# A change to a kernel

A Trainium2 kernel in raw Bass. Each change is traced through the code before it is run; then its result is given, and at the end why.

## The inputs

From the reference program:

~~~python
D_MODEL = 1024
BATCH = 1
SEQ = 128
DEPTH = 2
DEC_BATCH = 1
DEC_SEQ = 256
PAST_LEN = 128
GRID_W = 64
EPS = 1e-6
MLA_HEADS = 16
Q_RANK = 384
KV_RANK = 128
NOPE_DIM = 64
ROPE_DIM = 32
V_DIM = 64
ROPE_THETA = 10000.0
Q_BLOCK = 128
SSD_HEADS = 16
SSD_HEAD_DIM = 64
SSD_INNER = SSD_HEADS * SSD_HEAD_DIM
SSD_GROUPS = 2
SSD_STATE = 128
SSD_CONV_W = 5
SSD_CHUNK = 128
SSD_XBC = SSD_INNER + 2 * SSD_GROUPS * SSD_STATE
CONV_CH = 1024
CONV_W = 31
PEER_HEADS = 8
PEER_DQ = 256
N_KEYS = 128
N_EXPERTS = N_KEYS * N_KEYS
PEER_TOPK = 16
PEER_BLOCK = 128
N_BRANCH = 3
OFF_CQ = 0
OFF_CKV = OFF_CQ + Q_RANK
OFF_KR = OFF_CKV + KV_RANK
OFF_Z = OFF_KR + ROPE_DIM
OFF_XBC = OFF_Z + SSD_INNER
OFF_DT = OFF_XBC + SSD_XBC
OFF_GLU = OFF_DT + 2 * SSD_HEADS
N_IN = OFF_GLU + 2 * CONV_CH
kernel_name = "hybrid_mla_ssd_conv_peer_diffusion_step"
~~~

The reference program's inputs, by name, type and shape:

~~~text
x_prompt: float32 [1, 128, 1024]
x_sample: float32 [1, 256, 1024]
c: float32 [1, 1024]
cache_ckv: float32 [1, 2, 128, 128]
cache_krope: float32 [1, 2, 128, 32]
state_ssd_fwd: float32 [1, 2, 16, 64, 128]
state_ssd_bwd: float32 [1, 2, 16, 64, 128]
c_ctx: float32 [1024]
w_mod: float32 [2, 1024, 6144]
b_mod: float32 [2, 6144]
g_norm1: float32 [2, 1024]
g_norm2: float32 [2, 1024]
w_in: float32 [2, 1024, 5184]
w_gate: float32 [2, 1024, 3072]
b_gate: float32 [2, 3072]
g_q_norm: float32 [2, 384]
w_uq: float32 [2, 384, 1536]
g_kv_norm: float32 [2, 128]
w_ukv: float32 [2, 128, 2048]
w_attn_out: float32 [2, 1024, 1024]
ssd_conv_w: float32 [2, 5, 1536]
ssd_conv_b: float32 [2, 1536]
ssd_dt_bias: float32 [2, 2, 16]
ssd_a_log: float32 [2, 2, 16]
ssd_d: float32 [2, 16]
g_ssd_norm: float32 [2, 1024]
w_ssd_out: float32 [2, 1024, 1024]
cv_dw_w: float32 [2, 31, 1024]
cv_dw_b: float32 [2, 1024]
cv_ln_g: float32 [2, 1024]
cv_ln_b: float32 [2, 1024]
w_cv_pw2: float32 [2, 1024, 1024]
w_out: float32 [2, 1024, 1024]
w_peer_q: float32 [2, 1024, 2048]
peer_keys: float32 [2, 2, 128, 128]
peer_u: float32 [2, 16384, 1024]
peer_v: float32 [2, 16384, 1024]
g_final: float32 [1024]
~~~

## The kernel

This version passes the check below. Parts that the changes do not touch are left out, as marked.

~~~python
import math
from contextlib import ExitStack
import numpy as np
import concourse.bass as bass
from concourse import mybir
ALU = mybir.AluOpType
ACT = mybir.ActivationFunctionType
AX = mybir.AxisListType
F32 = mybir.dt.float32
U32 = mybir.dt.uint32
P = 128
D = 1024
KD = D // P
DEPTH = 2
T = 3
# ... lines 16 to 26 left out
SLOTS = PH * TOPK
# ... lines 28 to 33 left out
W_BR, W_OUT, W_PQ = 22, 34, 36
# ... lines 35 to 43 left out
class Groups:
    def __init__(self):
        self.names, self.by, self.banks, self.before = [], [], [], []
# ... lines 47 to 49 left out
    def add(self, name, by):
        b = self.rotation[self.turn % len(self.rotation)]
        self.turn += 1
        self.names.append(name)
        self.by.append(by)
        self.banks.append(b)
        self.before.append(self.held.get(b))
        self.held[b] = name
    def number(self, name):
        return self.index[name]
    def close(self):
# ... lines 61 to 64 left out
        for by in self.by:
            count[by] = count.get(by, 0) + 1
# ... lines 67 to 103 left out
def ssd_order():
    units = [(t, d, g) for t, d in SSD_UNITS for g in range(SG)]
    for i in range(len(units) + 1):
# ... lines 107 to 111 left out
        if i >= 1:
            u = units[i - 1]
            for m in GATES_BEFORE.get(i - 1, ()):
# ... lines 115 to 125 left out
def queries_chunk(m):
    return ("again", W_PQ + m // 4) if m < 8 else ("big", W_PQ + m // 4)
def plan():
    G = Groups()
    chunks, last = [], {}
    def use(chunk, group):
        if chunk not in last:
            chunks.append(chunk)
        last[chunk] = group
    def modulation(n, by):
        G.add(("mod", n), by)
        use(("big", W_MOD + n), ("mod", n))
    for what, i in first_norm_order():
        if what == "mod":
            modulation(i, "dve")
        else:
            G.add(("n1", *i), "act" if i[1] == 0 else "norm")
    G.add(("modT", 0), "dve")
    for m in range(KD):
        G.add(("gt", m), "act")
        use(("big", W_GLU + 2 * (m // 4)), ("gt", m))
        G.add(("a", m), "dve")
        use(("big", W_GLU + 2 * (m // 4) + 1), ("a", m))
    for t in range(T):
        G.add(("cqkv", t), "act")
        use(("big", W_CQKV), ("cqkv", t))
    for t in range(T):
        G.add(("krdt", t), "act")
        use(("small", 0), ("krdt", t))
    for m in range(XC):
        G.add(("xbc", m), "act")
        use(("big", W_XBC + m // 4), ("xbc", m))
    for h in range(2):
        for t in range(T):
            G.add(("z", h, t), "act")
            use(("big", W_Z + h), ("z", h, t))
# ... lines 162 to 169 left out
    for c in range(3):
        for t in range(T):
            G.add(("q", c, t), "act")
            use(("uq", c), ("q", c, t))
    for kt in range(4):
        for c in range(2):
            G.add(("v", kt, c), "dve")
            use(("ukv", 0), ("v", kt, c))
    for step, h in attention_order():
# ... lines 179 to 182 left out
        if step == "K":
            use(("ukv", 0), (step, h))
# ... lines 185 to 195 left out
    for step, u in ssd_order():
        if step == "MOD":
            modulation(u, "act")
        elif step == "GATE":
            G.add(("gate", 0, 0, u), "act")
            use(("big", W_BR), ("gate", 0, 0, u))
        elif step not in ("AB0", "AB1"):
            G.add((step, u), "dve")
    for n in LATE_BRANCHES:
        modulation(n, "act")
    for b, h, m in BRANCH_ORDER:
        if (b, h, m) == (1, 0, 0):
            for k in range(KD):
                G.add(("yT", k), "act")
        if (b, h) != (0, 0):
            G.add(("gate", b, h, m), "act")
            use(("big", W_BR + 4 * b + 2 * h), ("gate", b, h, m))
        G.add(("br", b, h, m), "dve")
        use(("big", W_BR + 4 * b + 2 * h + 1), ("br", b, h, m))
        if (b, h, m) in LN_AFTER:
            G.add((LN_AFTER[b, h, m], 0), "act")
    for step, i in front_order():
        if step == "OUT":
            G.add(("out", *i), "dve" if i in OUT_FIRST else "act")
            use(("big", W_OUT + i[0]), ("out", *i))
        if step == "N2":
            for c in range(2):
                G.add(("n2", i, c), "act")
        if step == "PQ0":
            G.add(("pq0", i), "act")
            use(("big", W_PQ + i), ("pq0", i))
        if step == "PS":
            G.add(("ps", 0, i), "act")
        if step == "PERM":
            G.add(("perm", 0, i), "dve")
        if step == "SPREAD":
            for c in range(2):
                for u in i:
                    G.add(("spread", 0, u, c), "act")
# ... lines 235 to 240 stand in the diff
        if step == "PERM":
            G.add(("perm", t, i), "dve")
        if step == "SPREAD":
            for c in range(2):
                for u in i:
                    G.add(("spread", t, u, c), "act")
        if step == "SCORES":
            G.add(("ps", t, i), "act")
    G.close()
    return G, chunks, last, acc
ACC = (6, 7)
BATCH = 4
NB = SLOTS // BATCH
NH = 6
SPREAD_PLACES = [0, 1, 2, 4, 3, 5]
OUT_FIRST = [(0, 0), (1, 0), (0, 1)]
OUT_LATER = [(1, 1), (0, 2), (1, 2)]
def front_order():
    for h, t in OUT_FIRST:
        yield "OUT", (h, t)
    yield "N2", 0
    yield "PQ0", 0
    yield "PS", 0
    yield "PQ0", 1
    yield "PS", 1
    yield "SPREAD", (0, 1, 2, 3)
    yield "OUT", OUT_LATER[0]
# ... lines 268 to 279 stand in the diff
    return [part] if len(part) < 4 else [part[:2], part[2:]]
def rounds_before(i):
    return sum(len(rounds(part)) for _, part in PARTS[:i])
def gather_order(t):
    out = []
    for qs in [part for x, part in PARTS if x == t]:
        turn = [(r, q) for r in range(8) for q in qs]
        out += [(*turn[(b + a) % len(turn)], a) for b in range(len(turn)) for a in range(4)]
    return out
def column(t, n):
    r, q, a = gather_order(t)[n]
    qs = next(part for x, part in PARTS if x == t and q in part)
    return 32 * qs[0] + 4 * len(qs) * r + 4 * (q - qs[0]) + a
def spreads(t):
    quads, first, last = [], [], []
    at = {}
    for n, (r, q, a) in enumerate(gather_order(t)):
        if at.get(a) is None or quads[at[a]] != (r, a):
            at[a] = len(quads)
            quads.append((r, a))
            first.append(n)
            last.append(n)
        last[at[a]] = n
    return quads, first, last
def spread_of(t):
    quads, first, last = spreads(t)
    out = []
# ... lines 307 to 320 stand in the diff
def last_batch(k, tiles=T):
    return max(n for n in range(tiles * SLOTS) if ROW_OF[n] == k) // BATCH
def use_before(own):
    return max((n for n in range(own) if ROW_OF[n] == ROW_OF[own]), default=None)
def expert_order():
    m = 0
    for t in range(T):
        quads, first, last = spreads(t)
        assert [u for u in range(len(quads)) if first[u] < BATCH] == [0, 1, 2, 3]
        placing = ["GATES", "PERM", "PLACE"]
        todo = []
        for x, part in PARTS[1:] if t == 0 else ():
            if x == t:
                todo += [("PIECE", t, part)] * PART_PIECES + [(what, t, part) for what in placing]
        own = len(todo)
        if t < T - 1:
            todo += [("SCORES", t + 1, c) for c in range(4)]
            part = next(part for x, part in PARTS if x == t + 1)
# ... lines 339 to 346 stand in the diff
        for b in range(NB):
            yield "DOTS", t, b
            us = tuple(u for u in range(len(quads)) if first[u] // BATCH == b + 1)
# ... lines 350 to 361 stand in the diff
                yield todo[done]
                done += 1
        yield "OUT", t, None
def gelu_first():
    held, placing, before = [], False, None
    for step, t, i in expert_order():
# ... lines 368 to 374 stand in the diff
        if step == "SUM":
            yield from held
            held = []
    assert not held
AHEAD = RING + 1
class Sems:
    def __init__(self, nc, names):
        self.all = {n: nc.alloc_semaphore(n) for n in names}
    def __getitem__(self, name):
        return self.all[name]
    def span(self):
        ids = [s.num for s in self.all.values()]
        assert max(ids) - min(ids) + 1 == len(ids)
        return range(min(ids), max(ids) + 1)
class Steps:
    def __init__(self, sem):
        self.sem, self.n = sem, 0
    def __call__(self, ins):
        ins.then_inc(self.sem, 1)
        self.n += 1
        return self.n
class Kernel:
    def __init__(self, nc, io):
        self.nc, self.io = nc, io
        self.G, self.chunks, self.last, self.acc_before = plan()
        self.extra = self.chunks.index(("big", W_PQ + 1))
        self.C = nc.alloc_sbuf_tensor("consts", [P, N_CONST], F32)
        self.x = nc.alloc_sbuf_tensor("x", [P, T, D], F32)
        self.hT = nc.alloc_sbuf_tensor("hT", [P, KD, TOK], F32)
        self.hn = nc.alloc_sbuf_tensor("hn", [P, T, D], F32)
        self.vec = nc.alloc_sbuf_tensor("vec", [P, N_VEC], F32)
        self.row = nc.alloc_sbuf_tensor("row", [P, N_ROW], F32)
        self.st = nc.alloc_sbuf_tensor("st", [P, 64], F32)
        self.pool_n = 30300
        self.ring0 = RING * CHUNK
# ... lines 410 to 422 left out
        self.S = Sems(nc, NAMES + [f"weights_landed{i}" for i in range(RING)] + [f"sums_landed{i}" for i in range(SUMS)])
# ... lines 424 to 437 left out
    def place(self, chunk):
        n = self.chunks.index(chunk)
        beside = n == self.extra or (self.layer and n == RING)
# ... lines 441 to 446 left out
    def load_weights(self, sp, l, upto):
        io = self.io
        while self.loaded < min(upto, len(self.chunks)):
            n = self.loaded
            kind, i = self.chunks[n]
            if n == self.extra:
                self.loaded += 1
                continue
            r = self.turn(n)
            if r >= RING:
                old = next(i for i in range(n) if i != self.extra and self.turn(i) == r - RING)
                sp.wait_ge(self.S["psum_full"], self.G.number(self.last[self.chunks[old]]) + 1)
# ... lines 459 to 464 left out
            self.loaded += 1
    def load_extra(self, sp, l):
        s = self.place(self.chunks[self.extra])
        src = self.io["w_big"][bass.ds(l, 1), self.chunks[self.extra][1]].rearrange("a p n -> p (a n)")
        sp.dma_start(self.arena[:, s:s + CHUNK], src).then_inc(self.S["extra_weights_landed"], 16)
    def load_ahead(self, sp, l):
        for n in range(AHEAD):
            assert self.chunks[n] == ("big", W_MOD + n)
            src = self.io["w_big"][bass.ds(l, 1), W_MOD + n].rearrange("a p n -> p (a n)")
            sp.dma_start(self.arena[:, n * CHUNK:(n + 1) * CHUNK], src).then_inc(self.ahead[n], 16)
    def wait_weights(self, pe, chunk):
        n = self.chunks.index(chunk)
        if self.layer and n < AHEAD:
            pe.wait_ge(self.ahead[n], 16)
            return
        if n == self.extra:
            pe.wait_ge(self.S["extra_weights_landed"], 16)
        else:
            r = self.turn(n)
            ahead = len(range(r % RING, AHEAD, RING)) if self.layer else 0
            pe.wait_ge(self.S[f"weights_landed{r % RING}"], 16 * (r // RING + 1 - ahead))
    def bank(self, name):
        return self.ps[self.G.bank(name)]
    def wait_bank(self, pe, name):
        assert self.G.names[self.pe_at] == name, (self.G.names[self.pe_at], name)
        self.pe_at += 1
        old = self.G.reused(name)
        if old is not None:
            self.wait_taken(pe, old)
    def wait_taken(self, eng, name):
        by, n = self.G.taken(name)
        eng.wait_ge(self.S[by + "_took"], n)
    def wait_full(self, eng, name):
        eng.wait_ge(self.S["psum_full"], self.G.number(name) + 1)
    def full(self, ins):
        ins.then_inc(self.S["psum_full"], 1)
    def took(self, ins, name):
        by, n = self.G.taken(name)
# ... lines 503 to 509 stand in the diff
         "y_ready", "yn_ready", "uc_ready", "sq_ready", "ln_std", "ln_ready", "uT_ready", "merged", "x_added",
         "soft_in", "soft_exp", "x_out", "routed", "dot_done", "gelu_done", "z_ready", "v_done", "spread_ready", "acc_taken", "pads",
         "ctx_loads", "c_landed", "silu_c", "skip_ready", "extra_weights_landed", "norm_rows", "gate_loads", "early_open", "rstd_ready", "mod_done",
         "bias_landed", "mod_biased", "lat_var", "dta_ready", "key_loads", "sums_inverse", "weights_normal", "part_sums", "sums_stored", "decays_in", "gates_ready", "squares"]
def modulate_and_norm(K, l):
    nc, S, io = K.nc, K.S, K.io
    rows = K.at(CHUNK, FIRST * 512)
    brow = K.at(CHUNK + 2048, FIRST * 512)
    grow = K.at(CHUNK + 4096, D)
    sq = K.at(CHUNK + 5120, D)
    mcol = K.at(CHUNK + 6144, 2 * KD, 2)
    steps = Steps(S["dve_step"])
    K.dve_steps = steps
    with nc.Block() as block:
        @block.sync
        def _(sp):
            if l:
                K.loaded = AHEAD
            else:
                sp.dma_start(K.cT.rearrange("p a b -> p (a b)"), io["c_rows"]).then_inc(S["c_landed"], 16)
                K.load_weights(sp, l, 1)
                sp.dma_start(K.x[:, :, :], io["x"].rearrange("(t p) n -> p t n", p=P)).then_inc(K.start, 16)
                sp.dma_start(K.C[:, :], io["consts"]).then_inc(K.consts, 16)
                K.load_weights(sp, l, 2)
            sp.dma_start(brow[0:2, :], io["mod_rows"][bass.ds(l, 1), 0:FIRST * 512].to_broadcast([2, FIRST * 512])).then_inc(S["loads"], 16)
            sp.dma_start(grow[0:2, :], io["mod_rows"][bass.ds(l, 1), 6 * D:7 * D].to_broadcast([2, D])).then_inc(S["loads"], 16)
            K.load_weights(sp, l, FIRST)
            sp.dma_start(K.vec[:, :], io["vecs"][bass.ds(l, 1)].rearrange("a p n -> p (a n)")).then_inc(S["loads2"], 16)
            sp.dma_start(K.row[:, :], io["rows"][bass.ds(l, 1), :].to_broadcast([P, N_ROW])).then_inc(S["loads2"], 16)
            K.load_weights(sp, l, FIRST + 3)
        @block.scalar
        def _(act):
            if l == 0:
                act.wait_ge(S["c_landed"], 16)
                nc.scalar.activation(K.cT, K.cT, ACT.Silu).then_inc(S["silu_c"], 1)
# ... lines 545 to 556 left out
        def _(pe):
            if l == 0:
                pe.wait_ge(S["silu_c"], 1)
            for what, i in first_norm_order():
                if what == "mod":
                    modulation_pe(K, pe, i)
                else:
                    t, c = i
                    pe.wait_ge(K.consts, 16)
                    pe.wait_ge(S["h_ready"], t + 1)
# ... lines 567 to 578 left out
        def _(dve):
# ... lines 580 to 582 left out
            for t in range(T):
                nc.vector.tensor_scalar(K.hn[:, t, :], K.x[:, t, :], K.st[:, 3 + t:4 + t], None, ALU.mult).then_inc(S["h_ready"], 1)
            dve.wait_ge(S["loads"], 32)
            for n in range(FIRST):
# ... lines 587 to 593 left out
                dve.wait_ge(S["dve_step"], k)
# ... lines 595 to 619 left out
        self.K, self.r, self.bias, self.gain = K, r, bias, gain
# ... lines 621 to 624 left out
        K = self.K
# ... lines 626 to 633 left out
        K = self.K
# ... lines 635 to 637 left out
        K = self.K
# ... lines 639 to 646 left out
        K = self.K
# ... lines 648 to 658 left out
def norm_act_stats(K, act, sq, which, before=0):
    nc, S = K.nc, K.S
# ... lines 661 to 668 left out
def norm_stats_dve(K, dve, which, before=0):
    nc, S = K.nc, K.S
# ... lines 671 to 675 left out
    dve.wait_ge(S["dve_step"], K.dve_steps(nc.vector.reciprocal(r, r)))
def norm_apply_dve(K, dve, mrow, srow, tiles):
    nc, S = K.nc, K.S
    for t in tiles:
# ... lines 680 to 682 left out
        dve.wait_ge(S["dve_step"], n)
        nc.vector.tensor_tensor(K.h2(t), K.h2(t), srow[:, c, :], ALU.add).then_inc(S["h_ready"], 1)
def norm2_act_take(K, act, tiles):
    for t in tiles:
        for c in range(2):
            name = ("n2", t, c)
            K.wait_full(act, name)
            K.took(K.nc.scalar.copy(K.hT[:, 4 * c:4 * c + 4, t * P:(t + 1) * P],
                                    K.bank(name)[:, :].rearrange("p (k n) -> p k n", k=4)), name)
def norm2_pe(K, pe, t):
    for c in range(2):
        name = ("n2", t, c)
        K.wait_bank(pe, name)
        for k in range(4):
            f = (4 * c + k) * P
            mm = K.nc.tensor.transpose(K.bank(name)[:, k * P:(k + 1) * P], K.h2(t)[:, f:f + P], K.ident)
        K.full(mm)
# ... lines 700 to 705 left out
def taps(K, dve, dst, src, wcol, bcol, width, length, m, done, ms):
    nc, S = K.nc, K.S
    before = {}
    for k in range(width):
        for j in ms:
            o, i = dst[j] if isinstance(dst, list) else dst[:, j, :], src[:, j % m, k:k + length]
            w = K.vec[:, wcol + width * j + k:wcol + width * j + k + 1]
            if k:
                dve.wait_ge(S["dve_step"], before[j])
# ... lines 715 to 737 left out
def rope(K, dve, src, dst, scratch, heads, t, done=None):
    nc, S, steps = K.nc, K.S, K.dve_steps
# ... lines 740 to 748 left out
    dve.wait_ge(S["dve_step"], n)
    n = steps(nc.vector.tensor_tensor(dst, src, cc, ALU.mult))
    dve.wait_ge(S["dve_step"], n)
# ... lines 752 to 758 left out
def project_in(K, l):
    nc, S, io = K.nc, K.S, K.io
# ... lines 761 to 768 left out
    with nc.Block() as block:
# ... lines 770 to 854 left out
        def _(dve):
# ... lines 856 to 867 left out
            dve.wait_ge(S["loads2"], 32)
# ... lines 869 to 879 left out
            dve.wait_ge(S["dve_step"], steps(nc.vector.reciprocal(st[:, 16:22], st[:, 16:22])))
# ... lines 881 to 901 left out
def attention(K, l):
    nc, S, io = K.nc, K.S, K.io
# ... lines 904 to 922 left out
    with nc.Block() as block:
# ... lines 924 to 944 left out
        def _(act):
            act.wait_ge(S["loads2"], 32)
# ... lines 947 to 1082 left out
        def _(dve):
# ... lines 1084 to 1102 left out
            for step, h in attention_order():
# ... lines 1104 to 1112 left out
                if step == "SB":
# ... lines 1114 to 1120 left out
                    dve.wait_ge(S["dve_step"], n)
# ... lines 1122 to 1135 left out
def ssd(K, l):
    nc, S, io = K.nc, K.S, K.io
# ... lines 1138 to 1167 left out
    with nc.Block() as block:
# ... lines 1169 to 1225 left out
        def _(act):
            act.wait_ge(S["dt_abs"], 1)
            nc.scalar.activation(ab, ab, ACT.Exp, scale=-1.0).then_inc(S["act_step"], 1)
            nc.scalar.activation(A, K.row[:, R_ALOG:R_ALOG + 32], ACT.Exp).then_inc(S["act_step"], 1)
            act.wait_ge(S["act_step"], 1)
# ... lines 1231 to 1256 left out
            for k in range(2 * len(units) + 1):
# ... lines 1258 to 1276 left out
                for m in GATES_BEFORE.get(i - 2, ()) if k % 2 else ():
# ... lines 1278 to 1350 left out
        def _(dve):
# ... lines 1352 to 1354 left out
            dve.wait_ge(S["dve_step"], n)
            nc.vector.scalar_tensor_tensor(out=ab, in0=raw, scalar=-1.0, in1=raw, op0=ALU.mult, op1=ALU.max).then_inc(S["dt_abs"], 1)
            n = steps(nc.vector.tensor_scalar(dt, raw, 0.0, None, ALU.max))
            dve.wait_ge(S["dve_step"], n)
            dve.wait_ge(S["dt_ln"], 1)
            n = steps(nc.vector.tensor_tensor(dt, dt, ab, ALU.add))
            dve.wait_ge(S["dve_step"], n)
            dve.wait_ge(S["act_step"], 2)
# ... lines 1363 to 1384 left out
            for step, u in ssd_order():
# ... lines 1386 to 1399 left out
                if step == "YD":
                    dve.wait_ge(S["skip_ready"], t + 1)
                    if (t, g) in y_last:
                        dve.wait_ge(S["dve_step"], y_last[(t, g)])
# ... lines 1404 to 1411 left out
                if step == "CS":
# ... lines 1413 to 1418 left out
                    else:
# ... lines 1420 to 1424 left out
                        dve.wait_ge(S["dve_step"], n)
# ... lines 1426 to 1436 left out
def branches(K, l):
    nc, S, io = K.nc, K.S, K.io
# ... lines 1439 to 1459 left out
    with nc.Block() as block:
# ... lines 1461 to 1467 left out
        def _(sp):
# ... lines 1469 to 1483 left out
            K.load_weights(sp, l, K.chunks.index(("big", W_PQ)) + 1)
        @block.scalar
        def _(act):
# ... lines 1487 to 1492 left out
            for i, (br, h, m) in enumerate(BRANCH_ORDER):
# ... lines 1494 to 1511 left out
                if LN_AFTER.get((br, h, m)) == "mu":
# ... lines 1513 to 1517 left out
                if LN_AFTER.get((br, h, m)) == "var":
# ... lines 1519 to 1557 left out
        def _(dve):
            for i, (br, h, m) in enumerate(BRANCH_ORDER):
# ... lines 1560 to 1562 left out
                if i == 4:
                    dve.wait_ge(S["stats_sqrt"], 2)
                    dve.wait_ge(S["dve_step"], steps(nc.vector.reciprocal(st[:, 27:30], st[:, 27:30])))
# ... lines 1566 to 1594 left out
                if (br, h, m) in LN_AFTER:
# ... lines 1596 to 1601 left out
                    else:
                        dve.wait_ge(S["dve_step"], steps(nc.vector.reciprocal(std, std)))
# ... lines 1604 to 1612 left out
def experts(K, l):
    nc, S, io = K.nc, K.S, K.io
# ... lines 1615 to 1619 left out
    assert last_batch(ROW_G) < G_BATCHES
# ... lines 1621 to 1643 left out
    masks = K.at(o3 + 1040, 4)
    keys = K.at(o3 + 1056, 2, P)
    spare = {0: K.at(o + 11264, 2 * D), 1: K.at(K.pool_n - 2 * D, 2 * D), ROW_C: K.at(o + 2816, 2 * D),
             ROW_G: K.at(o + 768, 2 * D), ROW_E: K.at(o + 4864, 2 * D), ROW_S: K.at(o + 9216, 2 * D)}
# ... lines 1648 to 1652 left out
    def row(k):
        if k in spare:
            return spare[k]
        a = K.place(("big", W_PQ + k // 2 - 1)) + k % 2 * 2 * D
        return K.arena[:, a:a + 2 * D]
    for n in range(T * SLOTS - BATCH, T * SLOTS) if l + 1 < DEPTH else ():
        assert ROW_OF[n] in spare or K.place(("big", W_PQ + ROW_OF[n] // 2 - 1)) >= AHEAD * CHUNK
    def landed(eng, t, n):
        own = t * SLOTS + n
        k = ROW_OF[own]
        eng.wait_ge(K.gathered[k], 16 * (l * ROW_OF.count(k) + ROW_OF[:own + 1].count(k)))
    steps = K.dve_steps
    with nc.Block() as block:
        @block.sync
        def _(sp):
            sp.dma_start(keys, io["keysT"][bass.ds(l, 1)].rearrange("a p n -> p (a n)").rearrange("p (d n) -> p d n", d=2)).then_inc(S["key_loads"], 16)
            K.load_weights(sp, l, len(K.chunks))
            sp.wait_ge(S["v_done"], G_BATCHES)
# ... lines 1671 to 1675 left out
        def _(pool):
            nc.gpsimd.memset(Z.rearrange("p a b c -> p (a b c)"), 0.0).then_inc(S["masks"], 1)
            nc.gpsimd.memset(masks, 0.0).then_inc(S["masks"], 1)
            pool.wait_ge(S["masks"], 2)
            for g in range(4):
                nc.gpsimd.memset(masks[32 * g:32 * g + 32, g:g + 1], 1.0).then_inc(S["masks"], 1)
            for t in range(T):
                for n in range(SLOTS):
# ... lines 1684 to 1686 left out
                    own = t * SLOTS + n
                    k = ROW_OF[own]
                    old = use_before(own)
                    if own in (ROW_OF.index(0), ROW_OF.index(ROW_S)):
                        K.wait_taken(pool, ("out", *OUT_LATER[-1]))
                        pool.wait_ge(S["x_added"], 3)
                    if old is None and k == ROW_G:
                        pool.wait_ge(S["x_added"], 6)
                    if old is None and k == ROW_C:
                        K.wait_full(pool, ("ps", 0, 3))
                    if old is None and 2 <= k < 6:
                        K.wait_full(pool, ("pq0", 1))
                    if old is None and 6 <= k < 10:
                        K.wait_full(pool, ("pq", 4 * (k // 2 - 3) + 3))
                    if k == ROW_E and t == T - 1:
# ... lines 1702 to 1708 left out
        def _(act):
            def take_scores(t, c):
                K.wait_full(act, ("ps", t, c))
                K.took(nc.scalar.copy(score_space(t, (c,)), K.bank(("ps", t, c))[:, :]), ("ps", t, c))
            def take_queries(c):
                K.wait_full(act, ("pq0", c))
                K.took(nc.scalar.copy(qT0[:, 4 * c:4 * c + 4, :],
                                      K.bank(("pq0", c))[:, :].rearrange("p (k n) -> p k n", k=4)), ("pq0", c))
            def take_out(i):
                K.wait_full(act, ("out", *OUT_LATER[i]))
                K.took(nc.scalar.copy(sent[:, i, :], K.bank(("out", *OUT_LATER[i]))[:, :]), ("out", *OUT_LATER[i]))
            def deviation(t):
                act.wait_ge(S["stats_sq"], 6 + t)
                nc.scalar.activation(K.h2(t), K.x[:, t, :], ACT.Square, accum_out=st[:, 32 + t:33 + t]).then_inc(S["stats_sq"], 1)
                act.wait_ge(S["stats_sq"], 7 + t)
                nc.scalar.activation(st[:, 35 + t:36 + t], st[:, 32 + t:33 + t], ACT.Sqrt, scale=1.0 / D, bias=K.eps)\
                    .then_inc(S["stats_sqrt"], 1)
            def soft(t, i):
                act.wait_ge(S["soft_in"], rounds_before(PARTS.index((t, i)) + 1))
                some = ex[:, 2 * i[0]:2 * i[-1] + 2, :]
                nc.scalar.activation(some, some, ACT.Exp).then_inc(S["soft_exp"], 1)
            def take_spread(t, us):
                before = sum(len(spreads(x)[0]) for x in range(t))
                for c in range(2):
                    for u in us:
                        if c == 0 and before + u == 0:
                            act.wait_ge(S["h_ready"], T + 1)
                        if c == 0 and before + u == 4:
                            act.wait_ge(S["h_ready"], 2 * T)
                        place, old = spread_places()[before + u]
                        if c == 0 and old:
                            act.wait_ge(S["dot_done"], old)
                        name = ("spread", t, u, c)
                        K.wait_full(act, name)
                        K.took(nc.scalar.copy(spread_h[:, SPREAD_PLACES[place], c * 512:(c + 1) * 512], K.bank(name)[:, :]), name)
            act.wait_ge(S["x_added"], 2)
            deviation(0)
            norm2_act_take(K, act, (0,))
            take_queries(0)
            take_scores(0, 0)
            take_queries(1)
            take_scores(0, 1)
            take_spread(0, (0, 1, 2, 3))
# ... lines 1752 to 1766 stand in the diff
                    K.wait_full(act, ("pq", i))
                    if i == 0:
                        act.wait_ge(S["v_done"], last_batch(ROW_E, 1) + 1)
# ... lines 1770 to 1776 stand in the diff
                        act.wait_ge(S["x_out"], t - 1)
                    take_scores(t, i)
                if step == "SPREAD":
                    take_spread(t, i)
                if step == "SUM":
                    j = t * NB + b
                    act.wait_ge(S["dot_done"], BATCH * (j + 1))
                    if j >= 2:
                        act.wait_ge(S["z_ready"], j - 1)
                    nc.scalar.activation(gel[:, j % 2, :], dots[:, j % 2, :], ACT.Gelu).then_inc(S["gelu_done"], 1)
        @block.tensor
        def _(pe):
            def scores(t, c, ready=True):
                if ready:
                    K.wait_bank(pe, ("ps", t, c))
                for j in range(4):
                    m = 4 * c + j
                    q = qT1[:, m, (t - 1) * P:t * P] if t else qT0[:, m, :]
                    mm = nc.tensor.matmul(K.bank(("ps", t, c))[:, j * P:(j + 1) * P], q, keys[:, m % 2, :], start=True, stop=True)
                K.full(mm)
            def queries(c, js):
                wt = K.weights(("big", W_PQ + c), KD, 512)
                for j in js:
                    for k in range(KD):
                        mm = nc.tensor.matmul(K.bank(("pq0", c))[:, j * P:(j + 1) * P], wt[:, k, j * P:(j + 1) * P],
                                              K.hT[:, k, 0:P], start=k == 0, stop=k == KD - 1)
                if js[-1] == 3:
                    K.full(mm)
            def out(h, t):
                w = K.weights(("big", W_OUT + h), KD, 512)
                K.wait_weights(pe, ("big", W_OUT + h))
                K.wait_bank(pe, ("out", h, t))
                for k in range(KD):
                    mm = nc.tensor.matmul(K.bank(("out", h, t))[:, :], merged[:, k, t * P:(t + 1) * P], w[:, k, :],
                                          start=k == 0, stop=k == KD - 1)
                K.full(mm)
            def permute(t, i):
                name = ("perm", t, i)
                K.wait_bank(pe, name)
                pe.wait_ge(S["perm_in"], 1 + PARTS.index((t, i)))
# ... lines 1817 to 1822 left out
                K.full(mm)
            def spread_out(t, us):
                quads = [spreads(t)[0][u] for u in us]
                assert len({a for _, a in quads}) == len(us)
                for c in range(2):
                    for u in us:
                        K.wait_bank(pe, ("spread", t, u, c))
                    for g in range(4):
                        for u, (r, a) in zip(us, quads):
                            rows, tok = slice(32 * a, 32 * a + 32), 32 * a + 4 * r + g
                            mm = nc.tensor.matmul(K.bank(("spread", t, u, c))[32 * g:32 * g + 32, :],
                                                  K.ident[rows, tok:tok + 1].to_broadcast([32, 32]),
                                                  K.h2(t)[rows, c * 512:(c + 1) * 512], start=True, stop=True)
                            if g == 3:
                                K.full(mm)
            pe.wait_ge(S["merged"], 16)
            for h, t in OUT_FIRST:
                out(h, t)
            pe.wait_ge(S["h_ready"], T + 1)
            norm2_pe(K, pe, 0)
            K.wait_taken(pe, ("n2", 0, 1))
            K.wait_weights(pe, ("big", W_PQ))
            K.wait_bank(pe, ("pq0", 0))
            queries(0, (0, 1, 2, 3))
            K.wait_bank(pe, ("ps", 0, 0))
            K.wait_bank(pe, ("pq0", 1))
            K.wait_weights(pe, ("big", W_PQ + 1))
            queries(1, (0,))
            pe.wait_ge(S["key_loads"], 16)
            K.wait_taken(pe, ("pq0", 0))
            scores(0, 0, False)
            queries(1, (1, 2, 3))
            K.wait_taken(pe, ("pq0", 1))
            scores(0, 1)
            spread_out(0, (0, 1, 2, 3))
            out(*OUT_LATER[0])
# ... lines 1859 to 1877 stand in the diff
                    if m == QUERY_ORDER[0]:
                        K.wait_taken(pe, ("n2", 2, 1))
                    wt = K.weights(queries_chunk(m), KD, 512)
                    K.wait_weights(pe, queries_chunk(m))
                    K.wait_bank(pe, ("pq", m))
                    for k in range(KD):
# ... lines 1884 to 1890 stand in the diff
                if step == "PERM":
                    permute(t, i)
                if step == "SPREAD":
                    spread_out(t, i)
                if step == "SUM":
                    j = t * NB + i
                    if i == 0:
                        if t == 0:
                            for old in K.acc_before:
                                K.wait_taken(pe, old)
                        else:
                            pe.wait_ge(S["acc_taken"], t)
                    pe.wait_ge(S["z_ready"], j + 1)
                    for c in range(2):
                        for a in range(BATCH):
                            n = BATCH * i + a
                            r = gather_order(t)[n][0]
                            rw = row(ROW_OF[t * SLOTS + n])
                            mm = nc.tensor.matmul(K.ps[ACC[c]][32 * a:32 * a + 32, :], Z[:, j % 2, a, 28 - 4 * r:60 - 4 * r],
                                                  rw[:, D + c * 512:D + (c + 1) * 512], start=i == 0, stop=i == NB - 1)
                    mm.then_inc(S["v_done"], 1)
        @block.vector
        def _(dve):
            def added(i):
                h, t = OUT_FIRST[i]
                name = ("out", h, t)
                K.wait_full(dve, name)
                if i >= 2:
                    dve.wait_ge(S["x_added"], i - 1)
                K.took(nc.vector.tensor_tensor(gated[:, i % 2, :], K.bank(name)[:, :], gt[:, min(t, 1), h * 512:(h + 1) * 512],
                                               ALU.mult), name)
                K.wait_taken(dve, name)
                xv = K.x[:, t, h * 512:(h + 1) * 512]
                nc.vector.tensor_tensor(xv, xv, gated[:, i % 2, :], ALU.add).then_inc(S["x_added"], 1)
            def added_later(i):
                h, t = OUT_LATER[i]
                K.wait_taken(dve, ("out", h, t))
                k = steps(nc.vector.tensor_tensor(sent[:, i, :], sent[:, i, :], gt[:, 1, h * 512:(h + 1) * 512], ALU.mult))
                dve.wait_ge(S["dve_step"], k)
# ... lines 1930 to 1936 left out
            def top16(src, vals, idx, ms):
                for m in ms:
                    k = steps(nc.vector.max(out=vals[:, m, 0:8], in_=src[:, m - ms[0], :]))
                dve.wait_ge(S["dve_step"], k)
# ... lines 1941 to 1943 left out
                dve.wait_ge(S["dve_step"], k)
# ... lines 1945 to 1948 left out
                dve.wait_ge(S["dve_step"], k)
# ... lines 1950 to 1952 left out
                dve.wait_ge(S["dve_step"], k)
# ... lines 1954 to 1956 left out
                dve.wait_ge(S["dve_step"], k)
            def chosen(hot, places, ids, out, heads):
# ... lines 1959 to 1964 left out
                dve.wait_ge(S["dve_step"], k)
# ... lines 1966 to 1968 left out
                dve.wait_ge(S["dve_step"], k)
                dve.wait_ge(S["dve_step"], steps(nc.vector.tensor_reduce(out[:, a:a + n], some, AX.X, ALU.add)))
            def route(t, some):
                for qs in rounds(some):
# ... lines 1973 to 1980 left out
                    dve.wait_ge(S["dve_step"], steps(nc.vector.tensor_copy(f1[:, ms, :], x1[:, ms, :])))
# ... lines 1982 to 1990 left out
                    dve.wait_ge(S["dve_step"], k)
# ... lines 1992 to 1999 left out
                    dve.wait_ge(S["dve_step"], k)
                    steps(nc.vector.tensor_copy(hf[:, a:e], hi[:, a:e]))
                    k = steps(nc.vector.tensor_copy(lf[:, a:e], lo[:, a:e]))
                    dve.wait_ge(S["dve_step"], k)
# ... lines 2004 to 2008 left out
                    dve.wait_ge(S["dve_step"], k)
                    k = steps(nc.vector.tensor_scalar(e1[:, a:e], e1[:, a:e], K.row[:, R_BASE:R_BASE + 1], None, ALU.add))
                    dve.wait_ge(S["dve_step"], k)
                    yield
            def gates(t, part):
# ... lines 2014 to 2017 left out
                dve.wait_ge(S["dve_step"], k)
                k = steps(nc.vector.reciprocal(sm[:, hs], sm[:, hs]))
                dve.wait_ge(S["dve_step"], k)
                nc.vector.tensor_tensor(ex[:, hs, :], ex[:, hs, :], sm[:, hs].unsqueeze(2).to_broadcast([P, n, TOPK]),
                                        ALU.mult).then_inc(S["perm_in"], 1)
            def permuted(t, part):
# ... lines 2024 to 2026 left out
                dve.wait_ge(S["masks"], 6)
# ... lines 2028 to 2033 left out
                dve.wait_ge(S["dve_step"], k)
                dve.sem_inc(S["routed"], 1)
                dst = gpm[:, t % 2, n:n + w, :].rearrange("p (r q a) m -> p r q a m", r=8, a=4)
                for r in range(8):
                    for q in range(e - a):
                        ins = nc.vector.tensor_tensor(dst[:, r, q], src[1][:, r, q].unsqueeze(2).to_broadcast([P, 4, 4]),
                                                      masks.unsqueeze(1).to_broadcast([P, 4, 4]), ALU.mult)
# ... lines 2041 to 2061 left out
            for step, t, i in expert_order():
# ... lines 2063 to 2073 left out
                if step == "DOTS":
                    for a in range(BATCH):
# ... lines 2076 to 2083 left out
                        U_rows = row(ROW_OF[t * SLOTS + n])[:, 0:D]
                        nc.vector.tensor_tensor_reduce(out=U_rows, in0=U_rows, in1=spread_h[:, SPREAD_PLACES[spread_places()[n_use][0]], :], scale=1.0, scalar=0.0,
                                                       op0=ALU.mult, op1=ALU.add, accum_out=dots[:, j % 2, a:a + 1]).then_inc(S["dot_done"], 1)
                if step == "SUM":
# ... lines 2088 to 2091 left out
                    else:
                        dve.wait_ge(S["masks"], 1)
                    cols = [column(t, BATCH * i + a) for a in range(BATCH)]
                    cuts = [0] + [a for a in range(1, BATCH) if cols[a] != cols[a - 1] + 5] + [BATCH]
                    for a, z in zip(cuts, cuts[1:]):
                        ins = nc.vector.tensor_tensor(
                            Z[:, j % 2, a:z, 28:32], gel[:, j % 2, a:z].unsqueeze(2).to_broadcast([P, z - a, 4]),
                            gpm[:, t % 2, cols[a]:cols[z - 1] + 1:5, :], ALU.mult)
                        if z < BATCH:
                            steps(ins)
                    ins.then_inc(S["z_ready"], 1)
                if step == "OUT":
                    dve.wait_ge(S["gate_loads"], 16)
                    dve.wait_ge(S["v_done"], (t + 1) * NB)
                    for c in range(2):
                        cs = slice(c * 512, (c + 1) * 512)
                        ins = nc.vector.tensor_tensor(tmp[:, cs], K.ps[ACC[c]][:, :], g2[:, min(t, 1), cs], ALU.mult)
                        if c:
                            ins.then_inc(S["acc_taken"], 1)
                        else:
                            k = steps(ins)
                    dve.wait_ge(S["dve_step"], k)
                    dve.wait_ge(S["acc_taken"], t + 1)
                    nc.vector.tensor_tensor(K.x[:, t, :], K.x[:, t, :], tmp, ALU.add).then_inc(S["x_out"], 1)
                    dve.wait_ge(S["x_out"], t + 1)
def spread_places():
    ends, out = [0] * NH, []
    for t in range(T):
        quads, first, last = spreads(t)
        for u in range(len(quads)):
            k = min(range(NH), key=lambda i: ends[i])
            assert ends[k] <= t * SLOTS + first[u] // BATCH * BATCH
            out.append((k, ends[k]))
            ends[k] = t * SLOTS + last[u] + 1
    return out
def trunk_kernel(nc, io):
# ... lines 2128 to 2134 stand in the diff
        ssd(K, l)
        branches(K, l)
        experts(K, l)
        assert K.loaded == len(K.chunks) and K.pe_at == len(K.G.names)
        nc.all_engine_barrier(sems_to_clear=S.span())
    final_norm(K)
def final_norm(K):
    nc, S, io = K.nc, K.S, K.io
    gf = K.at(0, D)
    sq = K.at(D, D)
    y = K.at(2 * D, T, D)
    K.dve_steps = Steps(S["dve_step"])
    with nc.Block() as block:
        @block.sync
        def _(sp):
            sp.dma_start(gf, io["g_final"].to_broadcast([P, D])).then_inc(S["loads"], 16)
            for t in range(T):
                sp.wait_ge(S["h_ready"], t + 1)
                sp.dma_start(io["y"][t * P:(t + 1) * P, :], y[:, t, :]).then_inc(S["stores"], 16)
            sp.wait_ge(S["stores"], 16 * T)
        @block.scalar
        def _(act):
            norm_act_stats(K, act, sq, 0)
        @block.vector
        def _(dve):
            norm_stats_dve(K, dve, 0)
            dve.wait_ge(S["loads"], 16)
            for t in range(T):
                nc.vector.scalar_tensor_tensor(out=y[:, t, :], in0=K.x[:, t, :], scalar=K.st[:, 3 + t:4 + t], in1=gf,
                                               op0=ALU.mult, op1=ALU.mult).then_inc(S["h_ready"], 1)
def kernel(**a):
    import concourse.bacc as _bacc
    from concourse.bass_utils import run_bass_kernel_spmd as _run
    a = {k: np.ascontiguousarray(v) for k, v in a.items()}
    L = DEPTH
# ... lines 2170 to 2244 left out
~~~

## The check

Each version is built for the chip and then run in the instruction-level simulator with its race detector on. The run must end, and the outputs must be finite and agree with the reference within bounds. A version can fail by a data race, a semaphore race, a deadlock, NaN or inf, wrong values, a read of memory that it has not written, or a refusal by the build. The simulator fills memory that was never written with NaN and refuses most reads of bytes that still belong to an earlier tile. The race detector takes semaphore waits and drains, with what follows from them, as order. Queue order serves between TensorE's matmuls and transposes, except in the row-tile case below; on another engine it does not order a compute instruction's write after an earlier compute instruction's read, whatever the distance. It also counts as data races, when nothing orders them, two engines on one PSUM bank and 32-partition quadrant, reads included; two matmuls from different row tiles of one tiling mode into one bank and quadrant; and two Pool instructions in which different Q7 cores both read or both write the same 16 partitions, the cores being counted from each operand's start partition. A wait on an engine's compute instruction covers its earlier compute instructions. Most reads of SBUF or PSUM bytes last written under another tensor's name are refused, padding included.

## Change 1, to the kernel above

~~~diff
--- before.py
+++ after.py
@@ -235,6 +235,12 @@
     acc = [G.held[b] for b in ACC]
     G.rotate(range(6))
     for step, t, i in expert_order():
+        if step == "N2":
+            for c in range(2):
+                G.add(("n2", i, c), "act")
+        if step == "PQ0" and i[1][0] == 0:
+            G.add(("pq0", i[0]), "queries")
+            use(("big", W_PQ + i[0]), ("pq0", i[0]))
         if step == "PQ":
             G.add(("pq", i), "act")
             use(queries_chunk(i), ("pq", i))
@@ -268,12 +274,6 @@
     yield "PERM", PARTS[0][1]
     for h, t in OUT_LATER[1:]:
         yield "OUT", (h, t)
-    yield "PQ0", 2
-    yield "PS", 2
-    yield "PQ0", 3
-    yield "PS", 3
-    yield "N2", 1
-    yield "N2", 2
 PARTS = [(0, (0,)), (0, (1,)), (0, (2, 3)), (1, (0, 1, 2, 3)), (2, (0, 1, 2, 3))]
 PART_PIECES = 10
 def rounds(part):
@@ -307,14 +307,17 @@
     for n, (r, q, a) in enumerate(gather_order(t)):
         out.append(max(u for u in range(len(quads)) if quads[u] == (r, a) and first[u] <= n))
     return out
-QUERIES = (1, 1, 2, 1, 2, 1, 2, 1, 2, 1, 1, 1)
+QUERIES = (0, 0, 0, 0, 0, 1, 1, 1, 1, 1, 2, 2, 2, 2, 3)
+QUERIES_0 = {1: [("PQ0", 2, (0, 1, 2, 3))], 3: [("PS", 2, None), ("PQ0", 3, (0, 1, 2, 3))], 5: [("PS", 3, None)]}
+SECOND, THIRD = 5, 13
 QUERY_ORDER = [8, 9, 10, 11, 12, 13, 14, 15, 0, 1, 2, 3, 4, 5, 6, 7]
 FIRST_TODO = len(QUERIES)
 ROW_C, ROW_G, ROW_E, ROW_S = 10, 11, 12, 13
 ROWS = 14
-G_BATCHES = 12
-ROW_OF = [1, ROW_E, 2, 3, 4, 5, 0, ROW_S, ROW_C, ROW_G] * 2 + [ROW_E, 1, 2, 3, 4, 5, 0, ROW_S, ROW_C, ROW_G]
-ROW_OF += [1, 2, 3, 4, 5, 0, ROW_S, ROW_C, ROW_G, 1, 6, 7, 2, 3, 4, 5, ROW_C, ROW_G]
+G_BATCHES = 14
+ROW_OF = [1, ROW_E, 2, 3, 4, 5, 0, ROW_S, ROW_G] * 4 + [ROW_C]
+ROW_OF += [1, ROW_E, 2, 3, 4, 5, 0, ROW_S, ROW_G, ROW_C] + [1, 2, 3, 4, 5, 0, ROW_S, ROW_G, ROW_C]
+ROW_OF += [1, 2, 3, 0, 4, 5, ROW_C, 6, 7, 8, 9, 4, 5, ROW_C]
 while len(ROW_OF) < T * SLOTS:
     ROW_OF += [0, 1, 6, 7, 2, 3, 8, 9, 4, 5, ROW_C]
 ROW_OF = ROW_OF[:T * SLOTS - 10] + [9, ROW_C, 4, 5, 6, 7, 0, 1, ROW_E, ROW_C]
@@ -339,8 +342,10 @@
             todo += [("PIECE", t + 1, part)] * (2 * PART_PIECES) + [(what, t + 1, part) for what in placing]
         total, done = len(todo), 0
         def due(b):
+            if t == 0 and b <= SECOND:
+                return own / 2 * b / SECOND
             if t == 0 and b < FIRST_TODO:
-                return own * b / (FIRST_TODO - 1)
+                return min(own, own / 2 + own / 2 * (b - SECOND) / (THIRD - SECOND))
             if t == 0:
                 return own + (total - own) * (b + 1 - FIRST_TODO) / (NB - 2 - FIRST_TODO)
             return total * (b + 1) / (NB - 4)
@@ -350,12 +355,16 @@
             for some in (us[:2], us[2:]):
                 if some:
                     yield "SPREAD", t, some
+            for step, c, js in QUERIES_0.get(b, ()) if t == 0 else ():
+                yield (step, t, (c, js)) if step == "PQ0" else ("SCORES", t, c)
             for _ in range(QUERIES[b] if t == 0 and b < len(QUERIES) else 0):
                 yield "PQ", None, QUERY_ORDER[m]
                 m += 1
             if b == NB - 1 and t < T - 1:
                 yield "SPREAD", t + 1, (0, 1)
             yield "SUM", t, b
+            for i in (1, 2) if (t, b) == (0, 0) else ():
+                yield "N2", t, i
             if b == NB - 1 and t < T - 1:
                 yield "SPREAD", t + 1, (2, 3)
             while done < total and done < due(b):
@@ -368,7 +377,7 @@
         placing = step == "PERM" or placing and step != "PLACE"
         after = step == "SPREAD" and before == "SPREAD"
         before = step
-        if step == "PQ" or step == "SPREAD" and (placing or after):
+        if step in ("PQ", "PQ0") or step == "SCORES" and t == 0 or step == "SPREAD" and (placing or after):
             held.append((step, t, i))
             continue
         yield step, t, i
@@ -503,7 +512,7 @@
         self.takes[by] += 1
         assert self.takes[by] == n, (name, self.takes[by], n)
         ins.then_inc(self.S[by + "_took"], 1)
-NAMES = ["perm_in", "masks","psum_full", "act_took", "dve_took", "norm_took", "dve_step", "act_step", "pool_step", "loads", "loads2",
+NAMES = ["perm_in", "masks","psum_full", "act_took", "dve_took", "norm_took", "queries_took", "dve_step", "act_step", "pool_step", "loads", "loads2",
          "loads3", "stores", "mod_scaled", "mod_stored", "stats_sq", "stats_var", "stats_sqrt", "h_ready",
          "x_conv_done", "x_silu", "u_conv_done", "cq_ready", "kv_ready", "kr_ready", "q_roped", "rope_rows",
          "max_ready", "dt_abs", "dt_ln", "cum_ready", "exps_ready", "exp_seg", "m_ready", "xdt_ready", "xw_ready",
@@ -1752,15 +1761,10 @@
             soft(*PARTS[0])
             for i in range(3):
                 take_out(i)
-            take_queries(2)
-            take_scores(0, 2)
             act.wait_ge(S["x_added"], 4)
             deviation(1)
             act.wait_ge(S["x_added"], 6)
             deviation(2)
-            take_queries(3)
-            take_scores(0, 3)
-            norm2_act_take(K, act, (1, 2))
             for step, t, i in gelu_first():
                 b = i
                 if step == "PQ":
@@ -1770,7 +1774,13 @@
                     K.took(nc.scalar.copy(qT1[:, i, :], K.bank(("pq", i))[:, 0:2 * P]), ("pq", i))
                 if step == "GATES":
                     soft(t, i)
-                if step == "SCORES":
+                if step == "N2":
+                    norm2_act_take(K, act, (i,))
+                if step == "PQ0" and i[1][-1] == 3:
+                    take_queries(i[0])
+                if step == "SCORES" and t == 0:
+                    take_scores(t, i)
+                if step == "SCORES" and t > 0:
                     act.wait_ge(S["routed"], sum(x < t for x, _ in PARTS))
                     act.wait_ge(S["v_done"], last_batch(ROW_S) + 1)
                     if t > 1:
@@ -1859,19 +1869,6 @@
             permute(*PARTS[0])
             for h, t in OUT_LATER[1:]:
                 out(h, t)
-            K.wait_weights(pe, ("big", W_PQ + 2))
-            K.wait_bank(pe, ("pq0", 2))
-            queries(2, (0, 1, 2, 3))
-            K.wait_taken(pe, ("pq0", 2))
-            scores(0, 2)
-            K.wait_weights(pe, ("big", W_PQ + 3))
-            K.wait_bank(pe, ("pq0", 3))
-            queries(3, (0, 1, 2, 3))
-            K.wait_taken(pe, ("pq0", 3))
-            scores(0, 3)
-            for t in (1, 2):
-                pe.wait_ge(S["h_ready"], T + t + 1)
-                norm2_pe(K, pe, t)
             for step, t, i in expert_order():
                 if step == "PQ":
                     m = i
@@ -1884,7 +1881,18 @@
                         mm = nc.tensor.matmul(K.bank(("pq", m))[:, 0:2 * P], wt[:, k, (m % 4) * P:(m % 4 + 1) * P],
                                               K.hT[:, k, P:TOK], start=k == 0, stop=k == KD - 1)
                     K.full(mm)
+                if step == "N2":
+                    pe.wait_ge(S["h_ready"], T + i + 1)
+                    norm2_pe(K, pe, i)
+                if step == "PQ0":
+                    c, js = i
+                    if js[0] == 0:
+                        K.wait_weights(pe, ("big", W_PQ + c))
+                        K.wait_bank(pe, ("pq0", c))
+                    queries(c, js)
                 if step == "SCORES":
+                    if t == 0:
+                        K.wait_taken(pe, ("pq0", i))
                     if (t, i) == (1, 0):
                         K.wait_taken(pe, ("pq", QUERY_ORDER[-1]))
                     scores(t, i)
@@ -2128,7 +2136,7 @@
     K = Kernel(nc, io)
     S = K.S
     for l in range(DEPTH):
-        K.layer, K.loaded, K.pe_at, K.takes = l, 0, 0, {"act": 0, "dve": 0, "norm": 0}
+        K.layer, K.loaded, K.pe_at, K.takes = l, 0, 0, {"act": 0, "dve": 0, "norm": 0, "queries": 0}
         modulate_and_norm(K, l)
         project_in(K, l)
         attention(K, l)
~~~

### Trace

1. Hunks in order.
- `plan`: expert loop gains groups `("n2", i, c)` by "act" and `("pq0", 2/3)` by "queries"; rotation is `range(6)`.
- `front_order`: drops PQ0/PS 2 and 3 and N2 1 and 2.
- Constants: `QUERIES`, `QUERIES_0`, `SECOND`, `THIRD`, `G_BATCHES` 12→14, `ROW_OF` head.
- `due`: new pacing for t = 0.
- `expert_order`: yields PQ0, SCORES 0 and N2.
- `gelu_first`: holds PQ0 and SCORES of t = 0.
- `NAMES`, `K.takes`: semaphore `queries_took`, key "queries".
- Scalar and tensor blocks: the front work moves into the loop (`qT0`, score space, `hT`).

2. Counts. `QUERIES` sums to 5·1 + 4·2 + 3 = 16, the length of `QUERY_ORDER`. Trips: b=5..9 give 8..12; b=10 gives 13,14; b=11 gives 15,0; b=12 gives 1,2; b=13 gives 3,4; b=14 gives 5,6,7. PQ0 2 falls at b=1, PS 2 and PQ0 3 at b=3, PS 3 at b=5. All counts fit.

3. Is the chunk order altered? Chunks enter at first use: W_OUT, W_OUT+1, W_PQ, W_PQ+1 (extra), W_PQ+2, W_PQ+3, then the two "again" chunks. That is the former order, so ring places stay. `last` of W_PQ+2 is pq 11 and of W_PQ+3 is pq 15, both later than pq0 2 and 3. The loader's `psum_full` waits still cover the last readers.

4. Do the takes keep group order? `K.took` asserts `self.takes[by] == n`. At b=1 the groups are two SPREADs, then PQ0 2. ScalarE yields SPREAD one, holds SPREAD two (`after`) and PQ0, then yields SUM, then the held ones in order. At b=0 N2 follows SUM, after the flush, and before any PQ0. At b=3 the held order is SPREAD two, PS 2, PQ0 3. Next-tile SCORES come after SUM, with `held` just emptied. Inside "act" the order is kept; "queries" counts 1, 2, and its dictionary entry is reset each layer.

5. Does the tensor queue deadlock at b=1, 3 or 5? `scores(0,2)` at b=3 does `K.wait_taken(pe, ("pq0", i))`; ScalarE takes pq0 2 after Gelu 1. Gelu 1 needs dots 0..7, which need spreads issued at b=0, and PE work up to the first SPREAD of b=1, whose copies come ahead of it on ScalarE, and no later PE work. `scores(0,3)` at b=5 needs pq0 3, taken after Gelu 3. A bank wait on a held take within batch b needs Gelu b, which needs DOTS b and `z_ready` b-1; neither needs SUM b on TensorE. The chain closes without a cycle.

6. N2 at b=0. TensorE does `pe.wait_ge(S["h_ready"], T + i + 1)`, then `norm2_pe`, then ScalarE takes both halves. The vector lines applying norm 2 to tiles 1 and 2 are left out; their inputs (deviation 1 and 2) still precede the loop on ScalarE. The first spread of u=4 at b=0 waits `h_ready` 2·T = 6 itself. PQ 8 at b=5 keeps `K.wait_taken(pe, ("n2", 2, 1))`, whose act count covers n2 1 as well. `queries(c)` reads `K.hT[:, k, 0:P]`, tile 0, taken under the front's n2 0 wait; N2 writes columns 128..383. No overlap.

7. Part pacing. `own` is 2·13 = 26. due(1)=2.6, giving 3 items; due(4)=10.4, giving 11 (ten pieces and GATES); due(5)=13, PERM and PLACE. Part (1,) is placed by b=5 and first used at batch 8 (n=32). Part (2,3) begins at b=6 (due 14.6): its scores were issued by b=5 and are taken after Gelu 5. due(12)=24.4 yields GATES and PERM; b=13 yields PLACE. First use is n=64, batch 16. The PERM to PLACE gap across b=13 makes the spreads held (`placing`), so Gelu 13 and then the vector PLACE do not wait on them. TensorE may wait for the perm bank at b=13, but SUM 13's Z needs only Gelu 13 and the earlier `v_done` 12. What route itself waits on for a score is left out.

8. `ROW_OF`: 9·4+1 = 37, +10 = 47, +9 = 56, +14 = 70, then period 11. 374 − 70 = 304 = 27·11 + 7; the old head of 48 gave 326 = 29·11 + 7, so the tail joins at the same phase. Shortest reuse distances: C at 55, 62, 69 (batches 13, 15, 17); 4 at 60, 67 (15, 16); 5 at 61, 68 (15, 17). Every earlier use is in an earlier batch, so waiting for `v_done` does not wait on its own batch.

9. Could a gather overwrite something now used later?
- Row C is first at n=36 and waits full ps 0 3, b=5; batch 9 needs it. `take_queries` 2 and 3 write `qT0` before that, and ps 0 3 is its last read.
- Row 6 is first at n=63 and waits pq 3, issued at b=13; needed in batch 15.
- Row 8 at n=65 waits pq 7, issued at b=14; needed in batch 16.
- Row G ends at n=54, batch 13 < 14; SyncE's gate load waits `v_done` 14.
- Row S ends at n=53; next-tile scores wait 14 and start at b≥15.
- Row E in tile 0 ends at n=38, batch 9; the qT1 take of pq 0 (after Gelu 11) waits `v_done` 10.
No stall and no overwrite shows.

10. Where `score_space(0, ·)` lies is left out. Could its later write now meet a gather? Rows E and 1 show no first-use wait, rows 2..5 wait only for pq0 1, rows 0 and S only for the outs, G only for `x_added` 6. None of these was tied to takes of scores 2 and 3 formerly, when the score had to survive until part (2,3) was routed. A shared byte would already have been a race then. The later write shortens the lifetime only at its start.

11. Removed waits: the front's `wait_weights` for W_PQ+2 and +3, bank waits and pq0 takes all reappear in the PQ0 and SCORES branches; the `h_ready` waits in N2. `acc_before` now names the last front holders of banks 6 and 7; `SUM` 0 waits on them, and their takes precede the loop. `deviation(1)` still follows all three `take_out`, so TensorE has finished reading `merged`.

12. Bank safety: the moved groups use `wait_bank`, so a bank is rewritten only after its reader's take semaphore. The Trainium skill's PSUM page asks for guarding by bank × quadrant; a whole-bank wait does that. Query matmuls are full-row and enter a bank only after the take, so a spread's row tile does not meet them there.

13. Weighing: the riskiest new access is `take_queries(2/3)` into `qT0` while gathers run; `K.wait_full(pool, ("ps", 0, 3))` closes it. The bank waits against held takes close through Gelu b not depending on SUM b. What stays open is unseen vector code and the score layout. The forecast is that it passes.

Verdict before the run: it passes the check (chance of passing: 77 in 100).

### Result

The version passed the check.

## Why change 1 passed

A near version deadlocked:

~~~text
DeadlockException: Deadlock detected!
simulate(): machine quiescent with 38 timeline(s) still parked — deadlock:
  Core 0: PE waits for ACT, ACT waits for PE.
  Core 0: PE is stuck at I-8031 (Matmult, kernel.py:1844): queries_took (Sem126) is 0 and must be >= 1. ACT I-6550 (TensorCopy, kernel.py:1725) would add 1, but comes 9 instructions after I-6535, where ACT is stuck; 3 more instructions would add to it.
  Core 0
~~~

From that version to this one:

~~~diff
--- before.py
+++ after.py
@@ -309,6 +309,5 @@
     return out
 QUERIES = (0, 0, 0, 0, 0, 1, 1, 1, 1, 1, 2, 2, 2, 2, 3)
-QUERIES_0 = {1: [("PQ0", 2, (0, 1))], 2: [("PQ0", 2, (2, 3))], 3: [("PS", 2, None), ("PQ0", 3, (0, 1))],
-             4: [("PQ0", 3, (2, 3))], 5: [("PS", 3, None)]}
+QUERIES_0 = {1: [("PQ0", 2, (0, 1, 2, 3))], 3: [("PS", 2, None), ("PQ0", 3, (0, 1, 2, 3))], 5: [("PS", 3, None)]}
 SECOND, THIRD = 5, 13
 QUERY_ORDER = [8, 9, 10, 11, 12, 13, 14, 15, 0, 1, 2, 3, 4, 5, 6, 7]
~~~

The easiest place to break is a PSUM bank that `("pq0", 2)` holds while TensorE goes on to later groups. `G.rotate(range(6))` makes the sixth group after it reuse its bank, and `K.wait_bank` makes TensorE wait there for `queries_took` >= 1.

Each trip from b=0 to b=6 adds two SPREADs of 2 × 2 = 4 groups. The sixth group after pq0 2 is therefore in the second SPREAD of b=2. In the passing version `1: [("PQ0", 2, (0, 1, 2, 3))]` issues all four column blocks at b=1, so `if js[-1] == 3: K.full(mm)` fires before that SPREAD. ScalarE can take the bank after Gelu 1, which needs no later TensorE work.

The near version left (2, 3) to b=2, where `expert_order` yields both SPREADs before the PQ0 step. TensorE stops in the SPREAD with `queries_took (Sem126) is 0 and must be >= 1`. The take, I-6550, is queued on ScalarE behind SPREAD copies that wait on `psum_full`, and TensorE's next increment of it is queued behind the stuck matmul. `psum_full` is one count over all groups, and pq0 2, whose `K.full` has not fired, is missing from it. By the code ScalarE is therefore parked at the last copy of the first SPREAD of b=2, one count short; the message puts that 9 instructions before the take.

The rule comes from the code: the bank rotation and the `wait_bank` assertion on group order.

On a chip. No chip run of this version is shown, and a pass in the simulator leaves that open.

The trace in hindsight. Step 5 decided it: pq0 2 is taken after Gelu 1, which needs "no later PE work", so a bank wait on it is met. It did not count the six-bank rotation, nor say that keeping the four column blocks in one PQ0 step is what lets the bank fill before the next SPREADs; that is the risk the near version shows.

The counts hold on recounting: 16 queries, `own` = 26, 304 = 27·11 + 7, and rows C, 4 and 5 in the batches given. Step 8's list of shortest distances leaves out row 0, at n=52 and n=59 (batches 13 and 14), also seven apart; its conclusion holds for that row too.

Steps 6, 7 and 10 rest partly on left-out vector code and on the place of `score_space`. The pass settles those doubts for the simulator only.

To carry over. When a PSUM accumulation in a bank of the rotation is moved into a loop or split over its trips, count the groups issued between its bank wait and its last matmul: if they reach the rotation length, the in-order TensorE stream waits for a take that its own later matmul must enable.
